# A change to a kernel

A Trainium2 kernel in raw Bass. Each change is traced through the code before it is run; then its result is given, and at the end why.

## The inputs

From the reference program:

~~~python
D_MODEL = 1024
BATCH = 1
SEQ = 1024
DEPTH = 2
DEC_BATCH = 1
DEC_SEQ = 32
PAST_LEN = 512
CHUNK = 64
QBLOCK = 128
N_A = DEPTH // 2
N_B = DEPTH - N_A
H_A = 8
DK_A = D_MODEL // (2 * H_A)
DV_A = D_MODEL // H_A
QK_A = H_A * DK_A
V_A = H_A * DV_A
IN_A = 2 * QK_A + 2 * V_A + 2 * H_A
H_B = 8
HD_B = D_MODEL // (2 * H_B)
K_B = H_B * 2 * HD_B
V_B = H_B * 2 * HD_B
Q_B = H_B * 2 * HD_B
D_FF = 4 * D_MODEL
EPS = 1e-6
NEG_INF = -1e30
kernel_name = 'yoco_mlstm_diffattn_stream_step'
_drawn_inputs = setup_inputs
def setup_inputs(seed: int = 0) -> dict:
    key = jax.random.key(seed)
    ks = jax.random.split(key, 32)
    def nrm(k, shape, scale):
        return jax.random.normal(k, shape, jnp.float32) * scale
    return {
        'x_prompt': nrm(ks[0], (BATCH, SEQ, D_MODEL), 1.0),
        'x_sample': nrm(ks[1], (DEC_BATCH, DEC_SEQ, D_MODEL), 1.0),
        'cache_k': nrm(ks[2], (DEC_BATCH, PAST_LEN, H_B, 2, HD_B), 1.0),
        'cache_v': nrm(ks[3], (DEC_BATCH, PAST_LEN, H_B, 2 * HD_B), 1.0),
        'state_c': nrm(ks[4], (N_A, DEC_BATCH, H_A, DK_A, DV_A), 0.5),
        'state_n': nrm(ks[5], (N_A, DEC_BATCH, H_A, DK_A), 0.5),
        'state_m': nrm(ks[6], (N_A, DEC_BATCH, H_A), 1.0),
        'w_in_a': nrm(ks[7], (N_A, D_MODEL, IN_A), D_MODEL ** -0.5),
        'b_i_a': nrm(ks[8], (N_A, H_A), 0.1),
        'b_f_a': 3.0 + nrm(ks[9], (N_A, H_A), 0.5),
        'g_h_a': 1.0 + nrm(ks[10], (N_A, V_A), 0.02),
        'w_out_a': nrm(ks[11], (N_A, V_A, D_MODEL), V_A ** -0.5),
        'g_kv': 1.0 + nrm(ks[12], (D_MODEL,), 0.02),
        'w_kv': nrm(ks[13], (D_MODEL, K_B + V_B), D_MODEL ** -0.5),
        'w_q_b': nrm(ks[14], (N_B, D_MODEL, Q_B), D_MODEL ** -0.5),
        'lambda_q1': nrm(ks[15], (N_B, HD_B), 0.1),
        'lambda_k1': nrm(ks[16], (N_B, HD_B), 0.1),
        'lambda_q2': nrm(ks[17], (N_B, HD_B), 0.1),
        'lambda_k2': nrm(ks[18], (N_B, HD_B), 0.1),
        'g_sub_b': 1.0 + nrm(ks[19], (N_B, V_B), 0.02),
        'w_o_b': nrm(ks[20], (N_B, V_B, D_MODEL), V_B ** -0.5),
        'g_mix_pre': 1.0 + nrm(ks[21], (DEPTH, D_MODEL), 0.02),
        'g_mix_post': 1.0 + nrm(ks[22], (DEPTH, D_MODEL), 0.02),
        'g_ffn_pre': 1.0 + nrm(ks[23], (DEPTH, D_MODEL), 0.02),
        'g_ffn_post': 1.0 + nrm(ks[24], (DEPTH, D_MODEL), 0.02),
        'w_up': nrm(ks[25], (DEPTH, D_MODEL, D_FF), D_MODEL ** -0.5),
        'w_down': nrm(ks[26], (DEPTH, D_FF, D_MODEL), D_FF ** -0.5),
    }
def setup_inputs(seed=0):
    import zlib
    import numpy as np
    out = dict(_drawn_inputs(seed))
    spreads = {}
    factors = {'g_h_a': 3.607,
     'g_kv': 2.857,
     'lambda_k2': 3.9,
     'g_sub_b': 5.544,
     'g_mix_post': 2.903,
     'g_ffn_pre': 3.21,
     'g_ffn_post': 3.373}
    for name, (base, spread) in spreads.items():
        noise = np.random.default_rng([zlib.crc32(name.encode()), seed]).standard_normal(out[name].shape)
        drawn = base * np.exp(spread * noise) if base else spread * noise
        out[name] = __import__('jax').numpy.asarray(drawn.astype(out[name].dtype))
    for name, factor in factors.items():
        out[name] = (out[name] * factor).astype(out[name].dtype)
    return out
~~~

## The kernel

This version passes the check below. Parts that the changes do not touch are left out, as marked.

~~~python
from contextlib import ExitStack
import math
import concourse.bass as bass
from concourse import mybir
F32 = mybir.dt.float32
F32R = mybir.dt.float32r
ALU = mybir.AluOpType
ACT = mybir.ActivationFunctionType
AX = mybir.AxisListType.X
P = 128
D = 1024
KB = D // P
SEQ, DEC = 1024, 32
T = SEQ + DEC
NG = 3
G = T // NG
PAST = 512
H = 8
DK, DV = 64, 128
LC = 128
NT = SEQ // P
NCH = NT + 1
NPAIR = H // 2
DFF = 4 * D
FFG = DFF // 512
# ... lines 26 to 35 left out
U_KV, N_KV = U_MLP0 + 8 * FFG, 16
U_Q = U_KV + N_KV
# ... lines 38 to 42 left out
G_KV = G_MLP0 + 36 * FFG
G_Q = G_KV + NG * N_KV
G_WO = G_Q + NG * KB
G_MLP1 = G_WO + NG * KB
RING = 6
GAINS = ["mix_pre0", "mix_pre1", "mix_post0", "mix_post1", "ffn_pre0", "ffn_pre1", "ffn_post0", "ffn_post1",
         "kv", "h", "sub"]
R_U, R_INTER, R_G, R_EM, R_LI, R_LF, R_M, R_FC = range(8)
def stream_step(nc, x_prompt, x_sample, cache_k, cache_v, state_c, state_n, state_m, w_in, b_i, b_f, g_h, w_out,
# ... lines 52 to 54 left out
    with ExitStack() as ctx:
        def sb(name, shape, dt=F32, scope=ctx):
            return scope.enter_context(nc.sbuf_tensor(name, shape, dt))
        sems = {}
        def sem(name):
            if name not in sems:
                sems[name] = ctx.enter_context(nc.semaphore(name))
            return sems[name]
        X = sb("X", [P, KB, T])
        XH = sb("XH", [P, KB, T], F32R)
        XL = sb("XL", [P, KB, T], F32R)
        WR = sb("WR", [P, 2, D])
        WH = sb("WH", [P, 2, D], F32R)
        WL = sb("WL", [P, 2, D], F32R)
        RB = sb("RB", [P, T])
        STG = sb("STG", [P, 2, T])
        SQ = sb("SQ", [P, T])
        TV = sb("TV", [P, 3, NCH])
        ident = sb("ident", [P, P])
        ones = sb("ones", [P, 1])
        GN = sb("GN", [P, len(GAINS) * KB])
        lam = sb("lam", [P, 8])
        half = sb("half", [P, NCH])
        mean_eps = sb("mean_eps", [P, 2])
        bg = sb("bg", [H, 4])
        MP = sb("MP", [H, NCH])
        with ExitStack() as sc:
            KK = sb("KK", [P, 2, NKEY], F32, sc)
# ... lines 83 to 88 stand in the diff
            OC = sb("OC", [P, 2, NCH, P], F32, sc)
            SQS = sb("SQS", [P, NCH, P], F32, sc)
            AS = sb("AS", [P, 6, 4], F32, sc)
            SM = sb("SM", [P, 2, 2, NCH], F32, sc)
            HS = sb("HS", [P, 4, NCH], F32, sc)
# ... lines 94 to 101 stand in the diff
        with ExitStack() as sc:
            with ExitStack() as under:
                OUTB = sb("OUTB", [P, 4, D], F32, under)
            HH = sb("HH", [P, 4, T], F32R, sc)
# ... lines 106 to 111 stand in the diff
            WG = sb("WG", [P, KB, 16], F32, sc)
            WGH = sb("WGH", [P, KB, 40], F32R, sc)
            WGL = sb("WGL", [P, KB, 40], F32R, sc)
            RST = sb("RST", [H, T], F32, sc)
# ... lines 116 to 135 left out
        PS = ctx.enter_context(nc.psum_tensor("PS", [P, 8, 512], F32))
        def gcol(name, k):
            j = GAINS.index(name) * KB
            return GN[:, j + k:j + k + 1] if isinstance(k, int) else GN[:, bass.ds(k + j, 1)]
        def grp(g):
            return slice(g * G, (g + 1) * G)
        def spare(e, mlp):
            if mlp:
                c = slice(2 * G, 2 * G + 256)
                return XH[:, 4 * e:4 * e + 4, c], XL[:, 4 * e:4 * e + 4, c]
            c = slice(e * G, e * G + 256)
# ... lines 147 to 152 stand in the diff
            row = OUTA[:, t, :] if t < 3 else WR[:, t - 3, :] if t < 5 else OUTB[0:P if t < NT else DEC, t - 5, :]
            return row[:, 512 * b:512 * b + 512]
        block = ctx.enter_context(nc.Block())
        w_in2, w_out2 = w_in[0], w_out[0]
# ... lines 157 to 178 left out
        class Tile:
# ... lines 180 to 214 left out
            def second_map(self):
                return P1[self.f, self.par, 0:self.keys]
        FILL = (2, 3, 4, 5, 6, 7)
        TAKE = (4, 6, 8)
        OUT_ROUND = (6, 7, 8)
        ATT_SET = 8
        PH = {n: i + 1 for i, n in enumerate(PHASES)}
# ... lines 222 to 228 stand in the diff
        def pieces(g):
            return [(3 * g + p, g * G + p * P, min(P, G - p * P)) for p in range(3)]
        class Items:
            def __init__(self, name):
                self.b, self.mlp = BOUNDS[name], name in MLP_BOUND
                if self.mlp:
                    self.order = [(o, g) for g in range(NG) for o in range(KB)]
# ... lines 236 to 256 left out
        def _(sp):
# ... lines 258 to 279 left out
            def load(w, s, src, k=KB):
                sp.wait_ge(sem("w_lo"), w - 1)
# ... lines 282 to 310 left out
            sp.wait_ge(sem("y_st"), 32 * NCH)
        @block.tensor
        def _(pe):
            mm_done, bank_free, w_lo = sem("mm_done"), sem("bank_free"), sem("w_lo")
            def three(out, lh, ll, rh, rl, start, stop):
                pe.matmul(out, lh, rh, start=start, stop=False)
                pe.matmul(out, lh, rl, start=False, stop=False)
                return pe.matmul(out, ll, rh, start=False, stop=stop)
            def unit(s, w_count, g0, behind=None):
                pe.wait_ge(w_lo, w_count)
                for g in range(NG):
                    bank = PS[:, 3 * s + g, 0:G]
                    pe.wait_ge(bank_free, g0 + (g + 1))
                    for k in range(KB):
                        ws = slice(k * P, k * P + P)
                        mm = three(bank, WH[:, s, ws], WL[:, s, ws], XH[:, k, grp(g)], XL[:, k, grp(g)],
                                   k == 0, k == KB - 1)
                    mm.then_inc(mm_done, 1)
                    if behind is not None:
                        behind(g)
            def dense(u0, g0, n=KB):
                with pe.Fori(1, n // 2) as i:
                    for s in range(2):
# ... lines 334 to 340 stand in the diff
                    for s in range(n):
                        for g in range(NG):
                            mm = three(PS[:, 3 * s + g, 0:G], WH[:, s, ws], WL[:, s, ws], XH[:, k, grp(g)],
                                       XL[:, k, grp(g)], k == 0, k == KB - 1)
                            if k == KB - 1:
                                mm.then_inc(mm_done, 1)
                    if behind is not None:
                        behind(k)
# ... lines 349 to 389 left out
            pe.wait_ge(sem("ident"), 2)
            pe.transpose(PS[:, 7, 0:88], gain_rows[:, :], ident[0:88, 0:88]).then_inc(sem("gains_turned"), 1)
# ... lines 392 to 407 left out
            for g in range(NG):
                pe.wait_ge(sem("x_lo0"), -(-(g + 1) * G // P))
# ... lines 410 to 475 left out
            def fill(C, g):
                s = (C.par + 1) % 2
                pe.wait_ge(w_lo, C.n + (FILL0 + 1))
                pe.wait_ge(bank_free, 3 * C.n + (RING + 3 * FILL0 + g))
                for k in range(KB):
                    ws = slice(k * P, k * P + P)
                    mm = three(PS[:, 7, 0:G], WH[:, s, ws], WL[:, s, ws], XH[:, k, grp(g)], XL[:, k, grp(g)],
                               k == 0, k == KB - 1)
                mm.then_inc(mm_done, 1)
# ... lines 485 to 497 left out
            pe.wait_ge(bank_free, RING + 3 * FILL0)
# ... lines 499 to 509 left out
            def out_last(name, u0, g0):
                for u in (2, 3):
                    unit(u % 2, u0 + u + 1, g0 + 3 * u)
                for g in range(NG):
                    for u in range(4, KB):
                        t = 4 * g + u - 4
                        if g == 0:
                            pe.wait_ge(w_lo, u0 + u + 1)
                        pe.wait_ge(bank_free, g0 + 12 + t + 1)
                        for k in range(KB):
                            if u < 6:
                                wh, wl = WH[:, u % 2, k * P:k * P + P], WL[:, u % 2, k * P:k * P + P]
                            else:
                                wh, wl = spare_block(u - 6, k)
# ... lines 524 to 526 left out
                        mm.then_inc(mm_done, 1)
# ... lines 528 to 530 left out
            def boundary(name, u0, g0):
                b, nu = BOUNDS[name], UNITS_AT[name]
                for g in range(NG):
                    for s in range(nu):
                        if g == 0:
                            pe.wait_ge(w_lo, u0 + s + 1)
                        pe.wait_ge(bank_free, g0 + nu * g + s + 1)
                        for k in range(KB):
# ... lines 539 to 545 stand in the diff
                                y_sums(name, 2)
                            if (g, s, k) == (0, 1, 1):
                                spread(name, "y2")
                            if (g, s, k) == (1, 0, 5):
                                x_sums(name, 1)
                            if (g, s, k) == (1, 1, 2):
                                spread(name, "x1")
                        mm.then_inc(mm_done, 1)
                def last_stat(g):
                    if g == 0:
                        x_sums(name, 2)
# ... lines 557 to 564 stand in the diff
                def group(j, first=False):
                    for m in range(4 if first else 0, 4):
                        unit(m % 2, 8 * j + (u0 + m + 1), 36 * j + (g0 + 3 * m))
                    for d in range(4):
                        s = d % 2
                        pe.wait_ge(w_lo, 8 * j + (u0 + 5 + d))
                        for b in range(2):
                            for g in range(NG):
                                pe.wait_ge(bank_free, 36 * j + (g0 + 12 + 6 * d + 3 * b + g + 1))
                                for k in range(4):
# ... lines 575 to 577 left out
                                    ws = slice(k * 256 + b * P, k * 256 + b * P + P)
                                    mm = three(PS[:, 3 * b + g, 0:G], WH[:, s, ws], WL[:, s, ws],
                                               HH[:, k, grp(g)], HL[:, k, grp(g)], k == 0, k == 3)
                                mm.then_inc(mm_done, 1)
# ... lines 582 to 587 left out
                for g in range(NG):
                    for d in range(4):
                        for b in range(2):
                            i = 8 * g + 2 * d + b
                            if g == 0 and b == 0:
                                pe.wait_ge(w_lo, 8 * j + (u0 + 5 + d))
                            pe.wait_ge(bank_free, 36 * j + (g0 + 12 + i + 1))
                            for k in range(4):
                                if d == 0 and b == 0:
                                    pe.wait_ge(sem("h_lo"), 12 * j + (96 * l + 3 * k + g + 1))
                                if d < 2:
                                    ws = slice(k * 256 + b * P, k * 256 + b * P + P)
                                    wh, wl = WH[:, d, ws], WL[:, d, ws]
                                else:
                                    wh, wl = (w[:, k, b * P:b * P + P] for w in spare(d - 2, True))
                                mm = three(PS[:, i % 6, 0:G], wh, wl, HH[:, k, grp(g)], HL[:, k, grp(g)], k == 0, k == 3)
                            mm.then_inc(mm_done, 1)
                            along(name, 2 * i + 2)
# ... lines 606 to 628 stand in the diff
                    pe.wait_ge(sem("a_exp"), 2 * t.n + (2 - 2 * back))
                if t.i == 0:
                    pe.wait_ge(bank_free, 3 * t.h + (RING + G_Q + 3))
                    pe.wait_ge(sem(f"k_in{t.hp}"), 16 * t.h + (32 - 16 * t.hp))
# ... lines 633 to 682 left out
            def att_fill(q, t):
# ... lines 684 to 687 left out
                if i0 == 0:
                    pe.wait_ge(sem("kc_in"), t.h + 1)
                    pe.wait_ge(w_lo, 2 * q + (U_Q + t.hp + 2))
                if i0 % 24 == 0:
                    pe.wait_ge(bank_free, 6 * q + (RING + unit0 + g))
                for k in range((i0 % 24) // 3, (i0 % 24) // 3 + 4):
                    ws = slice(k * P, k * P + P)
# ... lines 695 to 722 left out
            pe.wait_ge(sem("att_set"), ATT_SET)
# ... lines 724 to 734 left out
            def out_rows(t):
                L = P if t < NT else DEC
                pe.wait_ge(sem("x_new"), 72 + 8 * (-(-(t * P + L) // G)))
                if t < 3:
                    pe.wait_ge(bank_free, RING + G_MLP1 + 36 * FFG)
# ... lines 740 to 755 left out
        def _(act):
            mm_done, bank_free, w_hi = sem("mm_done"), sem("bank_free"), sem("w_hi")
            def split_hi(s, u2, g):
                act.wait_ge(sem(f"w_in{s}"), 16 * u2 + 16)
                if g is not None:
                    act.wait_ge(mm_done, g)
                act.activation(WH[:, s, :], WR[:, s, :], ACT.Copy).then_inc(w_hi, 1)
            def split_spare(e, u2, g, mlp):
                act.wait_ge(sem(f"w_in{e % 2}"), 16 * u2 + 16)
                act.wait_ge(mm_done, g)
                act.activation(spare(e, mlp)[0], raw_in(e % 2), ACT.Copy).then_inc(w_hi, 1)
            def take_first():
                for b, c in enumerate((slice(0, 512), slice(512, SEQ), slice(SEQ, T))):
                    act.wait_ge(sem("n0_spread"), b + 1)
                    act.activation(RB[:, c], PS[:, 6 + b % 2, 0:c.stop - c.start], ACT.Copy).then_inc(sem("rb"), 1)
            def take_rms(name, what):
                act.wait_ge(sem("tok_spread"), stat(name, what) + 1)
                act.activation(RB[:, grp(int(what[1]))], PS[:, 6, 0:G], ACT.Copy).then_inc(sem("rb"), 1)
            def square(it, i, freed):
                o, g = it.order[i]
                ps = PS[:, i % 6, 0:G]
                if it.mlp:
                    act.wait_ge(bank_free, freed + i + 1)
                else:
                    act.wait_ge(mm_done, freed - RING + i + 1)
# ... lines 781 to 784 left out
                if not it.mlp:
                    act.activation(Y[:, o, grp(g)], ps, ACT.Copy).then_inc(bank_free, 1)
            def x_step(name, j, pre):
                b, g, k = BOUNDS[name], j // KB, j % KB
                act.wait_ge(sem("x_new"), 24 * b + j + 1)
                act.activation(XH[:, k, grp(g)], X[:, k, grp(g)], ACT.Copy, scale=gcol(pre, k)).then_inc(sem("bx_hi"), 1)
# ... lines 791 to 794 left out
            def last_pass(name, pre, freed, u0, done):
                it = Items(name)
                for i in range(it.first, 24):
                    square(it, i, freed)
                    for n, what in ((10, "y0"), (18, "y1"), (22, "x0")):
                        if i == it.at(n) and (pre or what != "x0"):
                            take_rms(name, what)
                    for j in it.steps(i) if pre else ():
                        x_step(name, j, pre)
                    if pre and i == it.at(18):
                        split_hi(0, u0 // 2, done[0])
                    if pre and i == it.at(20):
                        split_hi(1, u0 // 2, done[1])
# ... lines 808 to 815 stand in the diff
            act.sem_inc(sem("x_cp_a"), 2)
            barrier(act, PH["load"])
            act.wait_ge(sem("gains_turned"), 1)
            act.activation(GN[:, :], PS[:, 7, 0:88], ACT.Copy).then_inc(sem("gains"), 1)
            def weights_hi():
                split_hi(0, 0, None)
                act.wait_ge(sem("wg_in"), 16)
                act.wait_ge(sem("wg_zero"), 2)
                act.activation(WGH[:, :, 0:8], WG[:, :, 0:8], ACT.Copy).then_inc(sem("wg_hi"), 1)
                act.activation(WGH[:, :, 32:40], WG[:, :, 8:16], ACT.Copy).then_inc(sem("wg_hi"), 1)
# ... lines 826 to 837 left out
            def x_hi(t):
                c, L = tile(t)
                act.wait_ge(sem("x_scaled"), t + 1)
                act.activation(XH[:, :, c], XG[:, t % 2, :, 0:L], ACT.Copy).then_inc(sem("x_hi0"), 1)
# ... lines 842 to 849 left out
            def store(s, dst, src, name="stg"):
                act.dma_start(dst, src).then_inc(sem(f"{name}{s}"), 16)
            def stored_unit(i, s, n3, dst, sigmoid=False):
                act.wait_ge(bank_free, n3 + (RING + 3))
                if sigmoid:
                    act.activation(STG[:, s, :], STG[:, s, :], ACT.Sigmoid).then_inc(sem("o_sig"), 1)
# ... lines 856 to 862 left out
            act.activation(tmp, tmp, ACT.Exp, scale=-1.0).then_inc(sem("g_exp"), 1)
# ... lines 864 to 867 left out
            act.activation(tmp, m_, ACT.Exp, scale=-1.0).then_inc(sem("g_fin"), 1)
            act.wait_ge(sem("g_inter"), 1)
            act.activation(rows[0:H, R_INTER, :], rows[0:H, R_INTER, :], ACT.Exp).then_inc(sem("g_fin"), 1)
            act.wait_ge(sem("g_fin"), 2)
            act.dma_start(gate_s.rearrange("r h t -> h r t"), rows[0:H, 0:2, :]).then_inc(sem("gate_st"), 16)
            act.dma_start(m_prompt[0].rearrange("b h -> h b"), rows[0:H, R_M, SEQ - 1:SEQ]).then_inc(sem("m_st"), 16)
            act.dma_start(m_sample[0].rearrange("b h -> h b"), rows[0:H, R_M, T - 1:T]).then_inc(sem("m_st"), 16)
# ... lines 875 to 973 left out
            for k in range(KB):
                act.wait_ge(sem("h_gated"), k + 1)
                act.activation(XH[:, k, :], Y[:, k, :], ACT.Copy).then_inc(sem("x_hi"), 1)
# ... lines 977 to 994 left out
            def mlp(l, u0, g0):
                def half(j, n, m, g):
                    act.wait_ge(bank_free, RING + 36 * j + (g0 + n + 1))
                    act.activation(HH[:, m, grp(g)], MT[:, n % 2, :], ACT.Square).then_inc(sem("h_hi"), 1)
# ... lines 999 to 1019 left out
                split_hi(1, 4 * j + u0 // 2 + 2, g1)
                for e in range(2):
                    split_spare(e, 4 * j + u0 // 2 + 3, g1, True)
                last_pass(("b1", "b3")[l], ("kv", None)[l], RING + g1, (U_KV, None)[l], (g1 + 18, g1 + 20))
            mlp(0, U_MLP0, G_MLP0)
            kp = k_prompt[0].rearrange("(t p) h a d -> h p t (a d)", p=P)
# ... lines 1026 to 1073 stand in the diff
            def load_ck(h):
                act.dma_start(CK[:, :, :], ck[h]).then_inc(sem("ck_in"), 16)
            def load_v(h, s):
# ... lines 1077 to 1082 stand in the diff
                    act.wait_ge(sem("a_ckT"), h + 1)
                    act.activation(KK[:, t.hp, SEQ:SCOL], PS[:, 7, :], ACT.Copy).then_inc(sem("kc_in"), 1)
                    split_hi(t.hp, q + (U_Q // 2 + 1), 6 * q + (G_Q + 3 * (t.hp + 1)))
                if t.i == 2 and more:
                    load_k(h + 1, 1 - t.hp)
                    load_ck(h + 1)
# ... lines 1089 to 1094 left out
                if not more:
                    if 1 <= t.i < H - 1:
                        k = t.i - 1
                        act.wait_ge(sem(f"o_in{k % 2}"), 16 * (k // 2 + 1))
                        act.activation(XH[:, k, :], STG[:, k % 2, :], ACT.Copy, scale=gcol("sub", k))\
                            .then_inc(sem("x_hi"), 1)
                    if t.i < H - 2:
# ... lines 1102 to 1105 left out
                        act.dma_start(STG[:, k % 2, :], o_s[k]).then_inc(sem(f"o_in{k % 2}"), 16)
# ... lines 1107 to 1118 left out
            def att_out(h, r, dst):
                act.wait_ge(sem("a_oT"), 3 * h + (r + 1))
                c = slice(512 * r, min(512 * r + 512, T))
                act.activation(dst[:, c], PS[:, 6, 0:c.stop - c.start], ACT.Copy).then_inc(sem("a_otc"), 1)
            def att_turned(t, first):
                act.wait_ge(sem("a_turned"), t.n + 1)
                if not (first and t.n < 2):
                    act.wait_ge(sem("a_out"), t.n - 1)
# ... lines 1127 to 1135 stand in the diff
                    t = Tile(q, m)
                    if m - 2 < TPT and not (first and m < 2):
                        att_turned(Tile(q, m - 2), first)
                    out = m < TPT and t.i in OUT_ROUND and not (first and t.hp == 0)
                    if out:
# ... lines 1141 to 1155 left out
            act.activation(XH[:, KB - 2, :], OTS, ACT.Copy, scale=gcol("sub", KB - 2)).then_inc(sem("x_hi"), 1)
# ... lines 1157 to 1161 left out
            act.activation(XH[:, KB - 1, :], OTL, ACT.Copy, scale=gcol("sub", KB - 1)).then_inc(sem("x_hi"), 1)
# ... lines 1163 to 1175 left out
        def _(dve):
            mm_done, bank_free, w_hi, w_lo = sem("mm_done"), sem("bank_free"), sem("w_hi"), sem("w_lo")
            def split_lo(s, u1):
                dve.wait_ge(w_hi, u1)
                dve.tensor_tensor(WL[:, s, :], WR[:, s, :], WH[:, s, :].bitcast(F32), ALU.subtract).then_inc(w_lo, 1)
            def split_spare(e, u1, mlp):
                dve.wait_ge(w_hi, u1)
                hi, lo = spare(e, mlp)
                dve.tensor_tensor(lo, raw_in(e % 2), hi.bitcast(F32), ALU.subtract).then_inc(w_lo, 1)
# ... lines 1185 to 1192 left out
            def step_lo(name, j, pre):
                g, k = j // KB, j % KB
                dve.wait_ge(sem("bx_hi"), 24 * BOUNDS[name] + j + 1)
                dve.scalar_tensor_tensor(XL[:, k, grp(g)], X[:, k, grp(g)], gcol(pre, k), XH[:, k, grp(g)].bitcast(F32),
                                         ALU.mult, ALU.subtract).then_inc(sem("bx_lo"), 1)
            def x_step(name, j, post, pre):
# ... lines 1199 to 1201 left out
                for b in range(0 if k == 0 else k + 1, min(k + 2, KB)):
                    dve.tensor_tensor(Y[:, b, grp(g)], Y[:, b, grp(g)], RB[:, grp(g)], ALU.mult).then_inc(sem("y_scaled"), 1)
# ... lines 1204 to 1222 left out
            def last_pass(name, post, pre, done, u0):
# ... lines 1224 to 1226 left out
                for i in range(it.first, 24):
                    o, g = it.order[i]
                    if it.mlp:
                        dve.wait_ge(mm_done, done + i + 1)
                        y = Y[:, o, grp(g)]
                        dve.tensor_tensor(y, y, PS[:, i % 6, 0:G], ALU.add).then_inc(bank_free, 1)
# ... lines 1233 to 1237 left out
                    for j in it.steps(i):
                        x_step(name, j, post, pre)
                        if pre and j:
                            add_x(it, j - 1)
                    if pre and i == it.at(19 if it.mlp else 20):
                        split_lo(0, u0 + 1)
                    if pre and i == it.at(21):
# ... lines 1245 to 1252 stand in the diff
                    if j == 14:
                        token_var(name, "y2")
                    if pre and j == 20:
                        token_var(name, "x1")
                if pre:
                    step_lo(name, 23, pre)
                    add_x(it, 23)
            def x_lo(k, gain, name):
                dve.wait_ge(sem("x_hi"), KB * SPLITS[name] + k + 1)
# ... lines 1262 to 1266 left out
                dve.scalar_tensor_tensor(XL[:, k, :], src, gcol(gain, k), XH[:, k, :].bitcast(F32),
                                         ALU.mult, ALU.subtract).then_inc(sem("x_lo"), 1)
# ... lines 1269 to 1273 left out
            dve.sem_inc(bank_free, RING)
# ... lines 1275 to 1285 left out
            def x_tile(t):
# ... lines 1287 to 1292 left out
                g0 = GAINS.index("mix_pre0") * KB
                dve.tensor_tensor(XG[:, t % 2, :, 0:L], X[:, :, c], GN[:, g0:g0 + KB].unsqueeze(2).to_broadcast([P, KB, L]),
                                  ALU.mult).then_inc(sem("x_scaled"), 1)
# ... lines 1296 to 1307 left out
            dve.wait_ge(sem("x_sumsq"), NCH)
            dve.tensor_scalar(TV[:, 1, :], TV[:, 0, :], 1.0 / D, EPS, ALU.mult, ALU.add).then_inc(sem("n0_var"), 1)
            link = [0]
            def ln(ins):
                link[0] += 1
                ins.then_inc(sem("lam"), 1)
                dve.wait_ge(sem("lam"), link[0])
# ... lines 1315 to 1327 left out
            def take(s, g, n):
                dve.wait_ge(mm_done, n)
                dve.tensor_tensor(STG[:, s, grp(g)], PS[:, 3 * s + g, 0:G], RB[:, grp(g)], ALU.mult)\
                    .then_inc(bank_free, 1)
# ... lines 1332 to 1476 left out
            for k in range(KB):
                if k == 0:
                    dve.wait_ge(sem("c_y"), NCH + 2)
# ... lines 1480 to 1498 left out
            def mlp(l, u0, g0):
# ... lines 1500 to 1507 left out
                def up(j, first=False):
                    name = ("b0", "b2")[l]
                    for n in range(12):
# ... lines 1511 to 1518 left out
                        dve.wait_ge(mm_done, 36 * j + (g0 + n + 1))
                        dve.scalar_tensor_tensor(MT[:, n % 2, :], PS[:, bank, 0:G], 0.0, RB[:, grp(g)], ALU.max, ALU.mult)\
                            .then_inc(bank_free, 1)
# ... lines 1522 to 1524 left out
                def group(j, first=False):
                    up(j, first)
                    for d in range(4):
                        split_lo((d + 1) % 2, 8 * j + (u0 + d + 6))
                        for b in range(2):
                            for g in range(NG):
                                n = 12 + 6 * d + 3 * b + g
                                dve.wait_ge(mm_done, 36 * j + (g0 + n + 1))
                                y = Y[:, 2 * d + b, grp(g)]
                                if first:
                                    dve.tensor_copy(y, PS[:, 3 * b + g, 0:G]).then_inc(bank_free, 1)
                                else:
                                    dve.tensor_tensor(y, y, PS[:, 3 * b + g, 0:G], ALU.add).then_inc(bank_free, 1)
                group(0, first=True)
                with dve.Fori(1, FFG - 1) as j:
                    group(j)
                j = FFG - 1
                up(j)
                split_lo(1, 8 * j + (u0 + 6))
                for e in range(2):
# ... lines 1545 to 1575 stand in the diff
            def take_q(g, n, s, bank):
# ... lines 1577 to 1583 stand in the diff
                h, more = t.h, not (last and t.hp == 1)
                if t.i == 0:
                    split_lo(t.hp, 2 * q + (U_Q + t.hp + 3))
                if t.i == 4 and not (first and t.hp == 0):
# ... lines 1588 to 1613 left out
            def att_norm(h, hp):
                dve.wait_ge(sem("a_pow"), h + 1)
                dve.tensor_tensor(OC[:, hp, :, :], OC[:, hp, :, :], HS[:, 3, :].unsqueeze(2).to_broadcast([P, NCH, P]),
                                  ALU.mult).then_inc(sem("a_on"), 1)
# ... lines 1618 to 1649 left out
            for t in range(5, NCH):
                dve.wait_ge(sem("y_turned"), t + 1)
                dve.tensor_copy(y_half(t, 1), PS[0:P if t < NT else DEC, 2 * (t % 3) + 1, :]).then_inc(sem("y_out_d"), 1)
        @block.gpsimd
        def _(pool):
# ... lines 1655 to 1659 left out
            pool.memset(ident[:, :], 0.0).then_inc(sem("ident"), 1)
            pool.wait_ge(sem("ident"), 1)
            pool.affine_select(out=ident[:, :], in_=ident[:, :], compare_op=ALU.not_equal, fill=1.0, base=0,
                               pattern=[[-1, P]], channel_multiplier=1).then_inc(sem("ident"), 1)
# ... lines 1664 to 1667 left out
            pool.memset(RST[:, 0:T:LC], 0.0).then_inc(sem("rst"), 1)
# ... lines 1669 to 1687 left out
            def mlp(l, g0):
                def group(j, first=False):
                    for n in range(12):
                        if first and n == 6:
                            token_pow(("b0", "b2")[l], "x2")
                        pool.wait_ge(sem("bank_free"), RING + 36 * j + (g0 + n + 1))
                        pool.tensor_tensor(M2[:, n % 2, :], MT[:, n % 2, :], MT[:, n % 2, :], ALU.mult)\
                            .then_inc(sem("h_sq"), 1)
                group(0, True)
                with pool.Fori(1, FFG) as j:
                    group(j)
# ... lines 1699 to 1706 stand in the diff
            pool.memset(OC[:, :, NT, :], 0.0).then_inc(sem("att_set"), 1)
            pool.wait_ge(sem("att_set"), 4)
            for r in (0, 64):
                pool.memset(MA[r:r + 1, 0:64], 1.0).then_inc(sem("att_set"), 1)
                pool.memset(MB[r:r + 1, 64:P], NEG).then_inc(sem("att_set"), 1)
# ... lines 1712 to 1750 left out
~~~

## The check

Each version is built for the chip and then run in the instruction-level simulator with its race detector on. The run must end, and the outputs must be finite and agree with the reference within bounds. A version can fail by a data race, a semaphore race, a deadlock, NaN or inf, wrong values, a read of memory that it has not written, or a refusal by the build. The simulator fills memory that was never written with NaN and refuses most reads of bytes that still belong to an earlier tile.

## Change 1, to the kernel above

~~~diff
--- before.py
+++ after.py
@@ -83,6 +83,8 @@
             VV = sb("VV", [P, 2, 13, P], F32, sc)
             QQ = sb("QQ", [P, 2, T], F32, sc)
             CK = sb("CK", [P, 4, P], F32, sc)
+            with ExitStack() as under:
+                OT = sb("OT", [P, 2, NCH, P], F32, under)
             P0 = sb("P0", [P, 3, D], F32, sc)
             P1 = sb("P1", [P, 2, D], F32, sc)
             TT = sb("TT", [P, 2, KB, P], F32, sc)
@@ -94,8 +96,6 @@
             MA = sb("MA", [P, P], F32, sc)
             MB = sb("MB", [P, P], F32, sc)
         OTS, OTL = SQ[:, :], STG[:, 0, :]
-        with ExitStack() as sc:
-            OT = sb("OT", [P, 2, NCH, P], F32, sc)
         Y = sb("Y", [P, KB, T])
         rows = Y
         XG = Y[:, :, :].rearrange("p k t -> p (k t)")[:, 0:2 * D].rearrange("p (j b t) -> p j b t", j=2, b=KB)
@@ -106,6 +106,8 @@
             HL = sb("HL", [P, 4, T], F32R, sc)
             with ExitStack() as under:
                 OUTA = sb("OUTA", [P, 3, D], F32, under)
+            with ExitStack() as under:
+                STG2 = sb("STG2", [P, 2, T], F32, under)
             MT = sb("MT", [P, 2, G], F32, sc)
             M2 = sb("M2", [P, 2, G], F32, sc)
         with ExitStack() as sc:
@@ -147,6 +149,12 @@
             return HH[:, :, c], HL[:, :, c]
         def raw_in(s):
             return WR[:, s, :].rearrange("p (k n) -> p k n", k=4)
+        def kv_stage(n):
+            return STG[:, n % 4, :] if n % 4 < 2 else STG2[:, n % 4 - 2, :]
+        def row_ops(n, g):
+            h = 3 * (n - 5) + g
+            end = lambda h: min(2 * (h + 1), 3 * (4 + h // 3) + h % 3 + 1)
+            return range(end(h - 1) if h else 0, end(h))
         def spare_block(e, k):
             return tuple(w[:, k // 2, (k % 2) * P:(k % 2) * P + P] for w in spare(e, False))
         def y_half(t, b):
@@ -222,7 +230,7 @@
         SPLITS = {n: i for i, n in enumerate(["h", "n2", "wo"])}
         BOUNDS = {n: i for i, n in enumerate(["b0", "b1", "b2", "b3"])}
         MLP_BOUND = ("b1", "b3")
-        UNITS_AT = {"b0": 3, "b1": 2, "b2": 3}
+        UNITS_AT = {"b0": 3, "b1": 4, "b2": 3}
         def stat(name, what):
             order = ("y0", "y1", "x0", "y2", "x1", "x2") if name != "b3" else ("y0", "y1", "y2")
             return 6 * BOUNDS[name] + order.index(what)
@@ -334,7 +342,7 @@
                         unit(s, 2 * i + (u0 + s + 1), 6 * i + (g0 + 3 * s))
             def first_pair(u0, g0, split, n=2, behind=None):
                 pe.wait_ge(w_lo, u0 + n)
-                pe.wait_ge(bank_free, g0 + RING)
+                pe.wait_ge(bank_free, g0 + 3 * n)
                 for k in range(KB):
                     pe.wait_ge(sem("x_lo"), KB * SPLITS[split] + k + 1)
                     ws = slice(k * P, k * P + P)
@@ -539,7 +547,7 @@
                             if s == 0:
                                 pe.wait_ge(sem("bx_lo"), 24 * b + 8 * g + k + 1)
                             ws = slice(k * P, k * P + P)
-                            wh, wl = (WH[:, s, ws], WL[:, s, ws]) if s < 2 else spare_block(s, k)
+                            wh, wl = (WH[:, s, ws], WL[:, s, ws]) if s < 2 else spare_block(s - 2 if name == "b1" else s, k)
                             mm = three(PS[:, (nu * g + s) % 6, 0:G], wh, wl, XH[:, k, grp(g)], XL[:, k, grp(g)],
                                        k == 0, k == KB - 1)
                             if (g, s, k) == (0, 0, 5):
@@ -557,8 +565,7 @@
                     if g == 1:
                         spread(name, "x2")
                 if name == "b1":
-                    last_stat(0)
-                    last_stat(1)
+                    unit(0, u0 + 5, g0 + 12, last_stat)
                 else:
                     unit(1, u0 + 4, g0 + 9, last_stat)
             def mlp(l, u0, g0):
@@ -606,23 +613,43 @@
             boundary("b0", U_MLP0, G_MLP0)
             mlp(0, U_MLP0, G_MLP0)
             boundary("b1", U_KV, G_KV)
-            def rows_of(s, v3, first=False):
-                pe.wait_ge(bank_free, RING + G_KV + 3 + v3 if first is False else RING + G_KV + 5)
-                pe.wait_ge(sem("kv_rows"), v3)
-                for t in range(NT):
-                    mm = pe.transpose(PS[:, 6 + t // 4, (t % 4) * P:(t % 4) * P + P], STG[:, s, t * P:t * P + P],
-                                      ident[:, :])
-                    if t % 4 == 3:
-                        mm.then_inc(sem("kv_turned"), 1)
-                pe.wait_ge(sem("kv_rows"), v3 + 1)
-                pe.transpose(PS[0:DEC, 6, 0:P], STG[:, s, SEQ:T], ident[:, :]).then_inc(sem("kv_turned"), 1)
-            rows_of(0, 0, True)
-            with pe.Fori(1, N_KV // 2) as i:
-                for s in range(2):
-                    unit(s, 2 * i + (U_KV + s + 1), 6 * i + (G_KV + 3 * s))
-                    rows_of(1 - s, 6 * i + 3 * (s - 1))
-            rows_of(1, 3 * (N_KV - 1))
-            first_pair(U_Q, G_Q, "n2", 1)
+            def row_op(q):
+                v, r = q // 3, q % 3
+                pe.wait_ge(bank_free, RING + G_KV + (9 + v if v < 4 else 3 * v + 3))
+                pe.wait_ge(sem("kv_rows"), max(q - 1, 0))
+                if r == 2:
+                    mm = pe.transpose(PS[0:DEC, 6 + q % 2, 0:P], kv_stage(v)[:, SEQ:T], ident[:, :])
+                else:
+                    for t in range(4):
+                        c = (4 * r + t) * P
+                        mm = pe.transpose(PS[:, 6 + q % 2, t * P:t * P + P], kv_stage(v)[:, c:c + P], ident[:, :])
+                mm.then_inc(sem("kv_turned"), 1)
+            def rows_behind(n):
+                def behind(g):
+                    for q in row_ops(n, g):
+                        row_op(q)
+                return behind
+            for n in range(5, N_KV - 1):
+                unit(n % 2, U_KV + n + 1, G_KV + 3 * n, rows_behind(n))
+            n = N_KV - 1
+            pe.wait_ge(w_lo, U_KV + n + 1)
+            pe.wait_ge(bank_free, G_KV + 3 * n + 3)
+            for k in range(KB):
+                ws = slice(k * P, k * P + P)
+                for g in range(NG):
+                    mm = three(PS[:, 3 + g, 0:G], WH[:, 1, ws], WL[:, 1, ws], XH[:, k, grp(g)], XL[:, k, grp(g)],
+                               k == 0, k == KB - 1)
+                    if k == KB - 1:
+                        mm.then_inc(mm_done, 1)
+                if k < KB - 1:
+                    mm.then_inc(sem("kv_last"), 1)
+                if k in (2, 5):
+                    rows_behind(n)(k // 3)
+            rows_behind(n)(2)
+            def last_rows(k):
+                if 4 <= k < 7:
+                    row_op(3 * N_KV - 7 + k)
+            first_pair(U_Q, G_Q, "n2", 1, last_rows)
             def att_scores(t, first):
                 back = 1 if t.i in (0, 4, 5, 6, 7, 8) else 2
                 if not (first and t.i < back and t.hp == 0):
@@ -808,8 +835,10 @@
                 for j in it.rest() if pre else ():
                     if j == 16:
                         take_rms(name, "y2")
-                    if j == 15 and not it.mlp:
-                        split_spare(2, u0 // 2 + 1, 0, False)
+                    if j == 15:
+                        split_spare(0 if it.mlp else 2, u0 // 2 + 1, 0, False)
+                    if j == 18 and it.mlp:
+                        split_spare(1, u0 // 2 + 1, 0, False)
                     x_step(name, j, pre)
                     if j == 20:
                         take_rms(name, "x1")
@@ -1026,48 +1055,27 @@
             ks = k_sample[0].rearrange("t h a d -> h t (a d)")
             vp = v_prompt[0].rearrange("(t p) h d -> h p t d", p=P)
             vs = v_sample[0].rearrange("t h d -> h t d")
-            def kv_unit(i, s, h, dp, ds_, keys, behind_split=None, first=False):
-                act.wait_ge(bank_free, RING + G_KV + 5 + s if first else RING + 6 * i + (G_KV + 3 * s + 3))
-                if keys:
-                    store(s, kT_s[h], STG[:, s, :], "kt_st")
-                if not first:
-                    split_hi(s, i + (U_KV // 2 + 1), 6 * i + (G_KV + 3 * s + 3))
-                if behind_split is not None:
-                    behind_split()
-                act.wait_ge(sem(f"kv_st{s}"), 32 * i)
-                for b in range(2):
-                    act.wait_ge(sem("kv_turned"), 6 * i + (3 * s + b + 1))
-                    act.activation(OT[:, s, 4 * b:4 * b + 4, :], PS[:, 6 + b, :].rearrange("p (t c) -> p t c", t=4),
-                                   ACT.Copy).then_inc(sem("kv_rows"), 1)
-                act.wait_ge(sem("kv_turned"), 6 * i + (3 * s + 3))
-                act.activation(OT[0:DEC, s, NT, :], PS[0:DEC, 6, 0:P], ACT.Copy).then_inc(sem("kv_rows"), 1)
-                act.wait_ge(sem("kv_rows"), 6 * i + (3 * s + 3))
-                store(s, dp[h], OT[:, s, 0:NT, :], "kv_st")
-                store(s, ds_[h], OT[0:DEC, s, NT, :], "kv_st")
-            split_hi(0, U_KV // 2 + 1, G_KV + 5)
-            split_hi(1, U_KV // 2 + 1, G_KV + 6)
-            take_rms("b1", "x2")
-            kv_unit(0, 0, 0, kp, ks, True, first=True)
-            kv_unit(0, 1, 1, kp, ks, True, first=True)
-            with act.Fori(1, 4) as i:
-                for s in range(2):
-                    kv_unit(i, s, 2 * i + s, kp, ks, True)
-            with act.Fori(4, 7) as i:
-                for s in range(2):
-                    kv_unit(i, s, 2 * i + (s - 8), vp, vs, False)
-            def queries_in(blocks):
-                for k in blocks:
-                    act.activation(XH[:, k, :], X[:, k, :], ACT.Copy, scale=gcol("mix_pre1", k)).then_inc(sem("x_hi"), 1)
-            kv_unit(7, 0, 6, vp, vs, False)
-            kv_unit(7, 1, 7, vp, vs, False, lambda: queries_in(range(2)))
-            queries_in(range(2, KB))
-            for s in range(2):
-                act.wait_ge(sem(f"kt_st{s}"), 16 * 4)
-                act.wait_ge(sem(f"kv_st{s}"), 32 * 8)
-            for a in range(2):
-                act.activation(lam[:, 2 + a:3 + a], lam[:, a:a + 1], ACT.Exp).then_inc(sem("lam_exp"), 1)
-            ck = cache_k[0].rearrange("(t p) h a d -> h p t (a d)", p=P)
-            cv = cache_v[0].rearrange("(t p) h d -> h p t d", p=P)
+            def row_op(q):
+                v, r = q // 3, q % 3
+                if r == 0 and v >= 2:
+                    act.wait_ge(sem(f"kv_st{v % 2}"), 32 * (v // 2))
+                act.wait_ge(sem("kv_turned"), q + 1)
+                ps = PS[:, 6 + q % 2, :]
+                if r == 2:
+                    act.activation(OT[0:DEC, v % 2, NT, :], ps[0:DEC, 0:P], ACT.Copy).then_inc(sem("kv_rows"), 1)
+                    act.wait_ge(sem("kv_rows"), q + 1)
+                    dp, ds_, h = (kp, ks, v) if v < H else (vp, vs, v - H)
+                    store(v % 2, dp[h], OT[:, v % 2, 0:NT, :], "kv_st")
+                    store(v % 2, ds_[h], OT[0:DEC, v % 2, NT, :], "kv_st")
+                else:
+                    act.activation(OT[:, v % 2, 4 * r:4 * r + 4, :], ps.rearrange("p (t c) -> p t c", t=4), ACT.Copy)\
+                        .then_inc(sem("kv_rows"), 1)
+            def keys_out(n):
+                act.wait_ge(bank_free, RING + G_KV + (9 + n if n < 4 else 3 * n + 3))
+                store(n % 4, kT_s[n], kv_stage(n), "kt_st")
+            def queries_in(k):
+                act.wait_ge(sem("kv_last"), k + 1) if k < KB - 1 else act.wait_ge(mm_done, G_KV + 3 * N_KV)
+                act.activation(XH[:, k, :], X[:, k, :], ACT.Copy, scale=gcol("mix_pre1", k)).then_inc(sem("x_hi"), 1)
             def load_k(h, s):
                 act.dma_start(KK[:, s, 0:SEQ], kT_s[h][:, 0:SEQ]).then_inc(sem(f"k_in{s}"), 16)
                 act.dma_start(KK[:, s, SCOL:NKEY], kT_s[h][:, SEQ:T]).then_inc(sem(f"k_in{s}"), 16)
@@ -1077,6 +1085,42 @@
                 act.dma_start(VV[:, s, 0:NT, :], vp[h]).then_inc(sem(f"v_in{s}"), 16)
                 act.dma_start(VV[:, s, NT:NT + 4, :], cv[h]).then_inc(sem(f"v_in{s}"), 16)
                 act.dma_start(VV[0:DEC, s, NT + 4, :], vs[h]).then_inc(sem(f"v_in{s}"), 16)
+            ck = cache_k[0].rearrange("(t p) h a d -> h p t (a d)", p=P)
+            cv = cache_v[0].rearrange("(t p) h d -> h p t d", p=P)
+            split_hi(0, U_KV // 2 + 2, G_KV + 9)
+            split_hi(1, U_KV // 2 + 2, G_KV + 10)
+            take_rms("b1", "x2")
+            for n in range(4):
+                keys_out(n)
+            for n in range(4, N_KV - 1):
+                if n >= 5:
+                    for g in range(NG):
+                        for q in row_ops(n, g):
+                            row_op(q)
+                split_hi(n % 2, (U_KV + n) // 2 + 1, G_KV + 3 * n + 3)
+                if 5 <= n <= H:
+                    keys_out(n - 1)
+                if n == 9:
+                    act.wait_ge(sem("kt_st0"), 16)
+                    load_k(0, 0)
+                    load_ck(0)
+                if n == 13:
+                    act.wait_ge(sem("kv_st0"), 32 * 5)
+                    load_v(0, 0)
+            for k in range(KB):
+                queries_in(k)
+                if k in (2, 5, 7):
+                    for q in row_ops(N_KV - 1, k // 3):
+                        row_op(q)
+            split_hi(1, (U_KV + N_KV) // 2, G_KV + 3 * N_KV)
+            for q in range(3 * N_KV - 3, 3 * N_KV):
+                row_op(q)
+            for s in range(4):
+                act.wait_ge(sem(f"kt_st{s}"), 16 * 2)
+            for s in range(2):
+                act.wait_ge(sem(f"kv_st{s}"), 32 * 8)
+            for a in range(2):
+                act.activation(lam[:, 2 + a:3 + a], lam[:, a:a + 1], ACT.Exp).then_inc(sem("lam_exp"), 1)
             def att_extras(q, t, first, last):
                 h, more = t.h, not (last and t.hp == 1)
                 if t.i == 0:
@@ -1127,9 +1171,6 @@
                 for src, dst in t.turned():
                     ins = act.activation(dst, src, ACT.Copy)
                 ins.then_inc(sem("a_t"), 1)
-            load_k(0, 0)
-            load_ck(0)
-            load_v(0, 0)
             act.wait_ge(sem("att_set"), ATT_SET)
             def att_turn_of_loop(q, first=False, last=False):
                 for m in range(TPT + (2 if last else 0)):
@@ -1245,8 +1286,10 @@
                         split_lo(1, u0 + 2)
                 add_square(it, 23)
                 for j in it.rest():
-                    if pre and j == 16 and not it.mlp:
-                        split_spare(2, u0 + 3, False)
+                    if pre and j == 16:
+                        split_spare(0 if it.mlp else 2, u0 + 3, False)
+                    if pre and j == 19 and it.mlp:
+                        split_spare(1, u0 + 4, False)
                     x_step(name, j, post, pre)
                     if pre:
                         add_x(it, j - 1)
@@ -1545,31 +1588,32 @@
                     split_spare(e, 8 * j + (u0 + 7 + e), True)
                 last_pass(("b1", "b3")[l], ("ffn_post0", "ffn_post1")[l], ("kv", None)[l], 36 * j + g0 + 12, (U_KV, None)[l])
             mlp(0, U_MLP0, G_MLP0)
-            for n in range(6):
-                s, g = n % 2, n // 2
-                if n == 4:
-                    split_lo(1, U_KV + 4)
+            for n in range(12):
+                s, g = n % 4, n // 4
+                if n == 8:
+                    split_lo(0, U_KV + 5)
+                    split_lo(1, U_KV + 6)
                     token_var("b1", "x2")
                 if s == 0:
                     rms_ready("b1", f"x{g}")
                 dve.wait_ge(mm_done, G_KV + n + 1)
-                dve.tensor_tensor(STG[:, s, grp(g)], PS[:, n, 0:G], RB[:, grp(g)], ALU.mult).then_inc(bank_free, 1)
-                if n == 0:
-                    split_lo(0, U_KV + 3)
-            def kv_unit(i, s, stored):
-                dve.wait_ge(sem("kv_turned"), 6 * i + (3 * s - 3))
-                dve.wait_ge(sem(f"kt_st{s}"), stored)
+                dve.tensor_tensor(kv_stage(s)[:, grp(g)], PS[:, n % 6, 0:G], RB[:, grp(g)], ALU.mult).then_inc(bank_free, 1)
+            def kv_unit(n, ahead=True):
+                dve.wait_ge(sem("kv_turned"), 3 * (n - 3))
+                if n < H + 4:
+                    dve.wait_ge(sem(f"kt_st{n % 4}"), 16 * (n // 4))
                 for g in range(NG):
-                    take(s, g, 6 * i + (G_KV + 3 * s + g + 1))
-                split_lo(s, 2 * i + (U_KV + s + 3))
-            with dve.Fori(1, 4) as i:
-                for s in range(2):
-                    kv_unit(i, s, 16 * i)
-            with dve.Fori(4, 8) as i:
-                for s in range(2):
-                    kv_unit(i, s, 16 * 4)
+                    if g == 2 and ahead:
+                        split_lo(n % 2, U_KV + n + 3)
+                    dve.wait_ge(mm_done, G_KV + 3 * n + g + 1)
+                    dve.tensor_tensor(kv_stage(n)[:, grp(g)], PS[:, 3 * (n % 2) + g, 0:G], RB[:, grp(g)], ALU.mult)\
+                        .then_inc(bank_free, 1)
+            for n in range(4, N_KV - 1):
+                kv_unit(n)
             for k in range(KB):
                 x_lo(k, "mix_pre1", "n2")
+            kv_unit(N_KV - 1, False)
+            split_lo(1, U_KV + N_KV + 2)
             dve.wait_ge(sem("lam_exp"), 2)
             ln(dve.tensor_tensor(lam[:, 4:5], lam[:, 3:4], lam[:, 2:3], ALU.subtract))
             ln(dve.tensor_scalar(lam[:, 5:6], lam[:, 4:5], LAM_INIT, None, ALU.subtract))
@@ -1577,7 +1621,6 @@
                 dve.wait_ge(mm_done, n)
                 dve.scalar_tensor_tensor(QQ[:, s, grp(g)], PS[:, bank, 0:G], ATT_SCALE, RB[:, grp(g)],
                                          ALU.mult, ALU.mult).then_inc(bank_free, 1)
-            dve.wait_ge(sem("att_set"), ATT_SET)
             for g in range(NG):
                 take_q(g, G_Q + g + 1, 0, g)
             def att_extras(q, t, first, last):
@@ -1699,8 +1742,9 @@
             boundary("b0")
             mlp(0, G_MLP0)
             boundary("b1")
-            pool.wait_ge(sem("kv_st0"), 32 * 8)
-            pool.wait_ge(sem("kv_st1"), 32 * 8)
+            for s in (2, 3):
+                pool.wait_ge(sem(f"kt_st{s}"), 16 * 2)
+            pool.wait_ge(sem("kv_turned"), 3 * N_KV)
             pool.memset(MA[:, :], 0.0).then_inc(sem("att_set"), 1)
             pool.memset(MB[:, :], 0.0).then_inc(sem("att_set"), 1)
             pool.memset(SM[:, :, :, :], 1.0).then_inc(sem("att_set"), 1)
~~~

### Trace

1. Hunks, in order.
- `OT` moves onto the base of `P0`. A new `STG2` sits on the base of `MT`/`OUTA`.
- `kv_stage`, `row_ops` and `UNITS_AT["b1"]` = 4 are new, and `first_pair` now waits for `g0 + 3 * n`.
- PE boundary b1 uses spare blocks 0 and 1, with unit 4 behind it carrying `last_stat`. Row transposes become `row_op(q)` on banks 6 and 7, and unit 15 runs with k outermost and `kv_last`.
- ACT gets spare splits at j 15/18, `row_op`, `keys_out`, `queries_in` and early `load_k`/`load_ck`/`load_v`.
- DVE gets spare splits at j 16/19, a 12-item take, a new `kv_unit`, and loses its `att_set` wait.
- Pool now waits on `kt_st2`, `kt_st3` and `kv_turned`.

2. Addresses, with the base at `KK`.
- `KK` 0..12544, `VV` ..25856, `QQ` ..34304, `CK` ..36352, `P0` ..48640, `P1` ..56832, `TT` ..65024, `OC` ..74240, `SQS` ..78848, then the small tensors.
- The overlay has `Y` 0..33792, `HH` ..50688, `HL` ..67584, and `STG2` 67584..76032.
- `OT` is 36352..45568, inside `P0` and over `HH`. `STG2` covers `MT`, `M2`, part of `OC` and part of `SQS`. It ends below `OUTA`'s 79872, so the peak does not grow from it.

3. Are the spare blocks in `HH`/`HL` free when written? ACT passes 0 as its `mm_done` wait. However, `square(it, 23)` has already waited `bank_free` for item 23, and DVE took that item after its `mm_done`. All down matmuls are therefore finished. DVE's own waits cover `HL`. Both `rest()` loops already act at j = 14 or 16 for this boundary, so 15, 18 and 19 should be visited, although the range itself is left out.

4. Can boundary b1 stall?
- PE (0,2) needs `w_lo` U_KV+3, which DVE gives at j 16. That needs only y2 sums, issued before (0,1,1).
- PE (0,3) needs U_KV+4 at j 19, after steps 16..18, which need the y2 spread at (0,1,1). It is already issued.
- The x1 spread at (1,1,2) precedes (1,2), the first item (i = 6) that needs a take. DVE can leave `last_pass` without anything later.

5. Banks: (4g+s)%6 equals DVE's n%6. Unit 4 waits `g0+13+g`, i.e. 7+g takes, and bank g last held item 6+g. Unit 5 needs 10+g takes, and banks 3..5 last held items 9..11. Both counts are exact.

6. Does x2 form a cycle? At n == 8 DVE has taken 8 items. `split_lo(0, U_KV+5)` needs ACT's split at `mm_done` G_KV+9, item 8, the last reader of `WH[0]`. Slot 1 uses item 9, so +10. PE unit 4 g = 0 and 1 need 7 and 8 takes, which are available. The x2 sums and spread then run, `take_rms` follows, and DVE takes item 8. Only then does g = 2 need 9 takes.

7. `row_ops` by hand: n=5 gives 0-1, 2-3, 4-5; n=6 gives 6..11; n=7 12..17; n=8 18..23 (`end(11)` = 24); n=9 24, 25, 26; n=15 42, 43, 44. `last_rows` adds 45..47 at k 4..6. All 48 occur once, in the same order on ACT.

8. Row bank reuse: `max(q - 1, 0)` means row q-2, same parity, has been copied. For q = 0 on bank 6, `bank_free` of 9 takes follows `rms_ready` x2, so ACT has read the spread.

9. Stage reuse: unit n overwrites n-4. `kv_turned >= 3*(n-3)` covers PE. `kt_st` 16*(n//4) covers stores: n=4 needs 16, n=8..11 need 32, later units need none. Unit 4's wait for 3 is met by PE inside unit 5, which needs only the first 12 takes. At n=8, q=21 needs 24 takes; DVE unit 7 needs `w_hi` U_KV+10, issued by ACT before its n=8 rows. No cycle.

10. Weights: after unit n ACT splits unit n+2 at `mm_done` G_KV+3n+3, and DVE waits U_KV+n+3. n=4 gives 7 and n=14 gives 17. The last pair is `(U_KV+N_KV)//2` on ACT and U_KV+18 on DVE. `keys_out(n-1)` follows the split that DVE needs.

11. `OT` slots: v waits `kv_st` 32*(v//2), all earlier stores on that slot. Its first write follows a transpose issued after the boundary matmuls, so the spare data under it is dead. The Trainium skill says matmuls start and complete in program order. ACT waits for 32*8 on both slots before attention writes `P0`.

12. Early loads: `kt_st0 >= 16` is the store of head 0. The second store on that semaphore follows DVE's own wait for 16, so increments cannot mix. The skill's warning about two DMAs sharing a semaphore is met for `kv_st` too, since each wait takes the full total. `kv_st0` of 160 is head v=8, i.e. `vp[0]`. `KK` and `VV` lie over dead `Y`, and `CK` ends where `OT` starts.

13. Unit 15 and queries: each `kv_last` comes after the g = 2 matmul of block k, so all XH/XL reads of k are finished before ACT writes XH; `x_lo` follows `x_hi`. PE q=42 needs 45 takes, available. DVE does all `x_lo` before taking unit 15. `first_pair` waits only G_Q+3, which is 45 takes, and banks 0..2 last held unit 14. q=45 at k=4 waits for 48 takes, which DVE reaches without PE. Other callers with n=2 still get 6.

14. Removed waits. Pool writes `OC` row NT over `STG2`; stores of slots 2 and 3 (32 each) and `kv_turned` 48 cover its readers. But Pool no longer implies that ACT has copied rows 46 and 47 from banks 6 and 7. Can attention overwrite them? DVE waits `lam_exp` 2, which ACT issues after those rows, before `take_q`; `att_scores` waits `bank_free` RING+G_Q+3. That restores the order. DVE's dropped `att_set` wait leaves only `take_q` on `QQ` unguarded, which no memset touches; PE and ACT still wait for it. Attention lines between are partly left out.

15. Operands: transposes write PSUM, ACT and DVE read it, and Pool touches only SBUF. No new form is illegal.

16. The counts balance and no cycle or unordered overlap shows. The riskiest new access is attention's reuse of banks 6 and 7 after the last row copies, closed by `dve.wait_ge(sem("lam_exp"), 2)` before `take_q`. The forecast is a pass; the remaining risk lies in lines left out.

Verdict before the run: it passes the check (chance of passing: 83 in 100).

### Result

The version passed the check. It also gave the right result on a Trainium2 chip.

## Why change 1 passed

A near version deadlocked:

~~~text
DeadlockException: Deadlock detected!
simulate(): machine quiescent with 7 timeline(s) still parked — deadlock:
  Core 0: ACT waits for DVE, DVE waits for PE, PE waits for ACT.
  The program has branches, so an instruction said to be still to come may never run.
  Core 0: ACT is stuck at I-11718 (DMACopy, kernel.py:880): bank_free (Sem116) is 402 and must be >= 405. DVE I-15084 (TensorTensor, kernel.py:1609) would add 1, but comes 1 instruction after I-15083, where DVE is stuck; 185 more instructions would add to it.
[cut]
~~~

From that version to this one:

~~~diff
--- before.py
+++ after.py
@@ -1099,6 +1099,6 @@
                             row_op(q)
                 split_hi(n % 2, (U_KV + n) // 2 + 1, G_KV + 3 * n + 3)
-                if n < H:
-                    keys_out(n)
+                if 5 <= n <= H:
+                    keys_out(n - 1)
                 if n == 9:
                     act.wait_ge(sem("kt_st0"), 16)
~~~

The place most easily broken is the ACT loop that mixes row copies with key stores. In it, `keys_out(n)` needs every take of unit n. DVE starts `kv_unit(4)` with `kv_turned` >= 3. PE can issue row 2 only after `pe.wait_ge(sem("kv_rows"), max(q - 1, 0))`, here 1, and only ACT's copy of row 0, at n == 5, supplies that.

The near version called `keys_out(n)` at n == 4, before any row copy. With G_KV = 384, that wait is RING + 384 + 15 = 405, and 402 means that only the first 12 takes had been made. ACT waits for unit 4's takes, DVE (likely) for `kv_turned`, PE (likely) for `kv_rows`: the printed ACT, DVE, PE cycle.

In the passing version `if 5 <= n <= H: keys_out(n - 1)` stands behind the rows of n. Rows 0 to 5 need at most 12 takes, which DVE makes without unit 4, so ACT copies them, `kv_turned` passes 3, and unit 4 is taken. Its low split waits for `w_hi` U_KV + 7, issued at n == 4. The deciding rule comes from the code: an in-order queue must not wait on a count that depends on its own later instruction.

The trace in hindsight. The forecast was right. Step 9 came closest: it asks how unit 4's wait for 3 is met and names unit 5's 12 takes. It leaves out that row 2 also needs `kv_rows` >= 1 from ACT, so the order of row copies and `keys_out` was never tested. Step 10 checks `keys_out(n-1)` only against the weight split. One reason in step 12 is false but harmless: the wait for `kv_st0` 160 at n == 13 does not take the full total, because the stores of v = 12 are issued just before it, at q = 38. Its stores are landed all the same, since ACT has already waited for 192 at q = 36. The pass settles the doubts over stage reuse and banks 6 and 7 in the simulator. Step 4 partly, and step 14's attention lines, rested on left-out code.

To carry over. When a store that waits for a unit's takes shares an in-order queue with the copies that free the transpose banks, follow the first trip through every semaphore of the loop, and check that the store stands behind the copies which those takes need.
